# A change to a kernel

A Trainium2 kernel in raw Bass. Each change is traced through the code before it is run; then its result is given, and at the end why.

## The inputs

From the reference program:

~~~python
D_MODEL = 1024
BATCH = 1
SEQ = 512
DEPTH = 1
GRID_W = 64
CTX_LEN = 256
RET_HEADS = 8
RET_QK_DIM = 64
RET_V_DIM = 128
RET_QK_WIDTH = RET_HEADS * RET_QK_DIM
RET_V_WIDTH = RET_HEADS * RET_V_DIM
CHUNK = 128
ROPE_BASE = 10000.0
FOURIER_GROUPS = 4
FOURIER_GROUP_DIM = 128
FOURIER_WIDTH = FOURIER_GROUPS * FOURIER_GROUP_DIM
Q_OFF = 0
K_OFF = Q_OFF + RET_QK_WIDTH
V_OFF = K_OFF + RET_QK_WIDTH
G_OFF = V_OFF + RET_V_WIDTH
F_OFF = G_OFF + RET_V_WIDTH
IN_COLS = F_OFF + FOURIER_WIDTH
N_BRANCHES = 2
FFN_DIM = 2816
CONV_W = 3
N_MOD = 6
EPS = 1e-6
A_GROUPS = 8
A_WIDTH = 1024
A_GROUP_DIM = A_WIDTH // A_GROUPS
N_HEADS = 16
N_KV_HEADS = 4
HEAD_DIM = 64
B_WIDTH = N_HEADS * HEAD_DIM
KV_WIDTH = N_KV_HEADS * HEAD_DIM
WINDOW = 128
BLOCK = 128
N_EXPERTS = 16
CAPACITY_FACTOR = 2
D_EXPERT = 2048
OFF_U = 0
OFF_VA = OFF_U + A_WIDTH
OFF_Q = OFF_VA + A_WIDTH
OFF_K = OFF_Q + B_WIDTH
OFF_VB = OFF_K + KV_WIDTH
OFF_GATE = OFF_VB + KV_WIDTH
_drawn_inputs = setup_inputs
def setup_inputs(seed=0):
    out = dict(first_inputs(seed))
    for name, value in second_inputs(seed + 1).items():
        if name != "x":
            out[name + "_2"] = value
    return out
def setup_inputs(seed=0):
    import zlib
    import numpy as np
    out = dict(_drawn_inputs(seed))
    spreads = {}
    factors = {'b_mod': 4.787,
     'norm1_w': 4.223,
     'b_branch_gate': 8.0,
     'norm2_w': 3.28,
     'conv_b': 8.0,
     'ctx_2': 8.0,
     'c_ctx_2': 6.144,
     'b_ada_2': 5.752,
     'norm1_g_2': 8.0,
     'b_merge_gate_2': 8.0,
     'gmlp_ln_g_2': 8.0,
     'gmlp_ln_b_2': 8.0,
     'b_spatial_2': 8.0,
     'attn_sink_2': 8.0,
     'w_proj_b_2': 3.289,
     'norm2_g_2': 8.0}
    for name, (base, spread) in spreads.items():
        noise = np.random.default_rng([zlib.crc32(name.encode()), seed]).standard_normal(out[name].shape)
        drawn = base * np.exp(spread * noise) if base else spread * noise
        out[name] = __import__('jax').numpy.asarray(drawn.astype(out[name].dtype))
    for name, factor in factors.items():
        out[name] = (out[name] * factor).astype(out[name].dtype)
    return out
~~~

## The kernel

This version passes the check below. Parts that the changes do not touch are left out, as marked.

~~~python
from contextlib import ExitStack
import numpy as np
import concourse.bass as bass
from concourse import mybir
F32 = mybir.dt.float32
F32R = mybir.dt.float32r
ALU = mybir.AluOpType
ACT = mybir.ActivationFunctionType
AX = mybir.AxisListType
P = 128
D = 1024
KT = D // P
L = 512
TT = L // P
LC = 256
CT = LC // P
SLOTS = 6
RAW = 3
HIGH = 3
SLOT = 4096
EPS = 1e-6
H1, DK, DV = 8, 64, 128
FFN = 2816
FT = FFN // P
# ... lines 25 to 31 stand in the diff
PAIRS = NE // 2
FQ = DE // 512
STEPS = 4
PAIR_CHUNKS = 6 * STEPS
# ... lines 36 to 39 left out
CONST = {}
_n = 0
for _name, _w in (("ident", 128), ("swap1", 128), ("swap2", 128), ("mask", 256), ("iota", 64),
                  ("age", 4), ("modsel", 2), ("routesel", NE)):
    CONST[_name] = (_n, _n + _w)
# ... lines 45 to 50 stand in the diff
    def add(self, name, by, width=1):
        if width == 2 and len(self.units) % 2:
            self.units.append(None)
        i = len(self.tiles)
        assert name not in self.where, name
        nth = sum(1 for t in self.tiles if t[1] == by) + 1
        self.tiles.append((name, by, len(self.units), nth, width))
        self.where[name] = i
        self.units += [i] * width
    def bank(self, name):
        return self.tiles[self.where[name]][2] % 8
    def before(self, name):
        _, _, u, _, w = self.tiles[self.where[name]]
        need = {}
        for v in range(u, u + w):
            for back in range(v - 8, -1, -8):
                if self.units[back] is not None:
                    _, by, _, nth, _ = self.tiles[self.units[back]]
# ... lines 69 to 71 left out
def plan_banks():
# ... lines 73 to 171 left out
    rope("q2", 8)
# ... lines 173 to 177 left out
    for t in range(TT):
        b.add(("vb", t), "A")
    for i in range(2):
# ... lines 181 to 194 stand in the diff
    norm("n4")
    b.add("routeT", "A")
    b.add("router", "D")
# ... lines 198 to 209 left out
def build_two_blocks(nc, x, c, ctx, c_ctx, w_mod, b_mod, norm1_w, w_in, ret_decay_f, ret_decay_b,
# ... lines 211 to 218 left out
    with es:
        def sb(name, *shape):
            return es.enter_context(nc.sbuf_tensor(name, [P, *shape], F32))
# ... lines 222 to 225 left out
        slots, slots_r = zip(*(two_types(f"weights{i}", SLOT) for i in range(SLOTS)))
# ... lines 227 to 235 left out
        small = sb("small", 160)
        ps = es.enter_context(nc.psum_tensor("ps", [P, 8 * 512], F32))
        def const(name):
            a, b = CONST[name]
            return cst[:, a:b]
        ident = const("ident")
        eps_col = small[:, 0:1]
        def at(off, *dims, rounded=False):
            n = int(np.prod(dims))
            assert off + n <= AW, (off, n)
            v = (arena_r if rounded else arena)[:, off:off + n]
            if len(dims) == 2:
                v = v.rearrange("p (a b) -> p a b", a=dims[0])
            if len(dims) == 3:
                v = v.rearrange("p (a b c) -> p a b c", a=dims[0], b=dims[1])
            if len(dims) == 4:
                v = v.rearrange("p (a b c d) -> p a b c d", a=dims[0], b=dims[1], c=dims[2])
            return v
        def slot(i, k):
            return slots[i % SLOTS][:, :].rearrange("p (k n) -> p k n", k=k)
        names = """landed0 landed1 landed2 landed3 landed4 landed5 chunk_free tile_full freed_a freed_d consts_in
            vecs_in bcast_in dve_chain pool_chain ones_ready silu_ready mods_ready high_ready low_ready
# ... lines 258 to 265 stand in the diff
        FREED = {"A": S["freed_a"], "D": S["freed_d"]}
        def tile(name):
            w = banks.tiles[banks.where[name]][4]
            k = banks.bank(name)
            return ps[:, k * 512:k * 512 + 512 * w]
        filled = []
        def claim(pe, name):
            for by, count in banks.before(name):
                pe.wait_ge(FREED[by], count)
            return tile(name)
        def fill(name, last):
            assert banks.where[name] == len(filled), name
            filled.append(name)
            last.then_inc(S["tile_full"], 1)
        def wait_full(eng, name):
            eng.wait_ge(S["tile_full"], banks.where[name] + 1)
            return tile(name)
        evacuated = {"A": 0, "D": 0}
        def free(name, by, last):
            _, b, _, nth, _ = banks.tiles[banks.where[name]]
            evacuated[by] += 1
            assert b == by and nth == evacuated[by], name
            if last is None:
                nc.vector.sem_inc(FREED[by], 1)
            else:
                last.then_inc(FREED[by], 1)
        def wait_freed(eng, name):
            _, by, _, nth, _ = banks.tiles[banks.where[name]]
            eng.wait_ge(FREED[by], nth)
# ... lines 295 to 356 left out
        gate_split = split.index(chunk_at["m2", "gate", "a", 0])
        def high_slot(i):
            return HIGH + i % 2
        def next_splits(issued, name):
            n = chunk_at[name]
            ahead = [i for i, m in enumerate(split) if m > n][:1]
            upto = ahead[0] + 1 if ahead and split[ahead[0]] <= n + 2 else len([m for m in split if m <= n])
# ... lines 364 to 453 left out
        q2 = at(4096, KT, L)
        kdup = at(8192, NKV, L)
        krot = at(10240, 2, L)
        rope_cs2 = at(11264, 2, L)
        raw2 = at(12288, 2, L)
# ... lines 459 to 470 stand in the diff
        xe = at(12288, KT, P)
        y_sb = at(13312, D)
        rt_work = at(15360, L)
# ... lines 474 to 476 left out
        aff = at(17408, TT, NE)
# ... lines 478 to 484 left out
        decay = small[:, 8:24]
        sink = small[:, 24:40]
        ea = small[:, 64:80]
# ... lines 488 to 498 stand in the diff
            sp.dma_start(cst[:, :], consts).then_inc(S["consts_in"], 16)
            rows = [
                (0, V1["c"], c), (0, V1["c_ctx"], c_ctx), (0, V1["norm1"], norm1_w), (0, V1["norm2"], norm2_w),
# ... lines 502 to 512 left out
            for k, v in enumerate((ret_decay_f[0], ret_decay_b[0])):
                sp.dma_start(small[:, 8 + 8 * k:16 + 8 * k], v.partition_broadcast(P)).then_inc(S["bcast_in"], 16)
            sp.dma_start(small[:, 24:40], attn_sink_2[0].partition_broadcast(P)).then_inc(S["bcast_in"], 16)
# ... lines 516 to 531 left out
            def load(it, m):
# ... lines 533 to 538 left out
                sp.dma_start(slots[m % SLOTS][:, :], src).then_inc(S[f"landed{m % SLOTS}"], 16)
# ... lines 540 to 556 left out
        def _(pe):
# ... lines 558 to 811 left out
            for cc in range(TT):
                pe.wait_ge(S["ln_ready"], cc + 1)
                for g in range(NG):
                    t = claim(pe, ("mix", g)) if cc == 0 else tile(("mix", g))
                    last = pe.matmul(t[:, cc * P:(cc + 1) * P], va[:, cc, g * P:(g + 1) * P], ws_t[:, g, :],
                                     start=True, stop=True)
                    if cc == TT - 1:
                        fill(("mix", g), last)
            roped("q2", ("in2", 4), 0, 4, "swap2", raw2)
            roped("q2", ("in2", 5), 4, 4, "swap2", raw2, first=lambda: swap("q2", 3, "swap2", raw2))
            swap("q2", 7, "swap2", raw2)
            roped("k2", ("in2", 6), 0, 2, "swap2", raw2)
            swap("k2", 1, "swap2", raw2)
            token_tiles(("in2", 6), [("vb", t) for t in range(TT)], h_parts, c0=256, width=256)
# ... lines 826 to 877 stand in the diff
            pe.wait_ge(S["router_in"], 16)
            r = claim(pe, "routeT")
            for k in range(KT):
# ... lines 881 to 884 left out
            fill("routeT", last)
            r = claim(pe, "router")
# ... lines 887 to 894 left out
            pe.wait_ge(S["aff_ready"], 1)
# ... lines 896 to 899 left out
            pe.wait_ge(S["rank_ready"], 1)
# ... lines 901 to 904 left out
            pe.wait_ge(S["wsel_ready"], TT - 2)
# ... lines 906 to 925 left out
            def widen(it, j, first, full):
                wa, wb = expert_chunk(it, first + 2 * j, 2), expert_chunk(it, first + 2 * j + 1, 2)
                b0 = 0 if first == 0 else 4
# ... lines 929 to 992 left out
        def _(act_e):
# ... lines 994 to 1009 left out
            def norm_affine(m, dst, width, a, shift, high=None, nth=None):
                for k in range(KT + 1):
                    if k < KT:
                        act_e.wait_ge(S["scaled"], KT * m + k + 1)
                        A(dst[:, k, 0:width], dst[:, k, 0:width], ACT.Identity, bias=shift(k), scale=a(k)).then_inc(
# ... lines 1015 to 1017 left out
            def round_h(nth, k, high, src):
                act_e.wait_ge(S["h_plain"], KT * nth + k + 1)
                A(high(k, 0, src.shape[2]), src[:, k, :], ACT.Copy).then_inc(S["h_rounded"], 1)
            issued = [0]
            def prepare(name):
                for i in next_splits(issued, name):
# ... lines 1024 to 1027 left out
                    A(slots_r[high_slot(i)][:, 0:n], slots[sl][:, 0:n], ACT.Copy).then_inc(S["high_ready"], 1)
# ... lines 1029 to 1042 left out
            def branch_highs(tag, p):
                for k in range(branches[tag][p][1]):
                    A((h_high, h_low)[p][:, k, :], branch_views[tag][p][:, k, :], ACT.Copy).then_inc(
                        S["branch_high"], 1)
            def merge_gates(tag, vi):
                for i, (kind, part, nq) in enumerate(MERGE):
                    prepare((tag, kind, part, nq))
                    if kind == "gate":
                        first = 8 if (tag == "m1") == (part == "a") else 0
                        for n in range(4):
                            col = V1["b_gate"] + first + 4 * nq + n
                            copy_out((tag, "gate", part, nq, n), merge_views[tag]["ab".index(part)][:, 4 * nq + n, :],
                                     ACT.Sigmoid, bias=cols[:, vi, col:col + 1])
                    if i == 3:
                        if tag == "m1":
                            wait_freed(act_e, ("z", FG - 1))
                        else:
                            act_e.wait_ge(S["ya_ready"], NG)
                        branch_highs(tag, 0)
                    if i == 4:
# ... lines 1063 to 1069 stand in the diff
                        for k in range(KT):
                            act_e.wait_ge(S["merged_ready"], (0 if tag == "m1" else KT) + k + 1)
                            A(h_high[:, k, :], merge_views[tag][0][:, k, :], ACT.Copy).then_inc(S["merged_high"], 1)
                    if tag == "m1":
# ... lines 1074 to 1095 left out
            A(ea, decay, ACT.Exp).then_inc(S["decay_exp"], 1)
            act_e.wait_ge(S["decay_ready"], 1)
            for d in range(2):
                for t in range(CT):
                    c0 = CONST["age"][0] + 2 * d + t
                    A(ctxw[:, d, t, :], lg[:, 8 * d:8 * d + 8], ACT.Exp, scale=cst[:, c0:c0 + 1]).then_inc(
# ... lines 1102 to 1112 left out
            def decayed_queries(j):
# ... lines 1114 to 1116 left out
                A(qdec[:, 0, :], tpos, ACT.Exp, scale=qcol[:, 0, j:j + 1]).then_inc(S["table_in"], 1)
                A(qdec[:, 1, :], tpos, ACT.Exp, scale=qcol[:, 1, j:j + 1],
                  bias=qcol[:, 2, j:j + 1]).then_inc(S["table_in"], 1)
            def decay_table(h):
                if h >= 2:
                    wait_freed(act_e, ("s", h - 2, TT - 1))
                tb, c0, c1 = table[:, h % 2, :], (TT - 1) * P, TT * P
# ... lines 1124 to 1126 left out
                A(tb[:, c0:c1], tb[:, c0:c1], ACT.Exp).then_inc(S["table_exp"], 1)
# ... lines 1128 to 1170 left out
            def round_act(k):
                act_e.wait_ge(S["act_ready"], k + 1 if k < FT - 2 else FT)
                A(act_high(k), act[:, k, :], ACT.Copy).then_inc(S["act_high"], 1)
            for j in range(UPN):
                prepare(("up", j))
                for n in range(4):
                    f = 2 * j + n % 2 + (FT if n >= 2 else 0)
                    t = wait_full(act_e, ("up", j, n))
                    if j:
                        act_e.wait_ge(S["act_ready"], 2 * (j - 1) + 1 + n % 2)
                    A(conv[:, n, :], t, ACT.Identity, bias=cols[:, 2, 44 + f:45 + f],
                      scale=cols[:, 1, 44 + f:45 + f]).then_inc(S["conv_mid"], 1)
                for n in range(2):
                    wait_freed(act_e, ("up", j, n))
                    A(gelu_a[:, n, :], conv[:, n, :], ACT.Gelu_apprx_tanh).then_inc(S["gelu_ready"], 1)
# ... lines 1186 to 1211 left out
            for hh in range(2):
                prepare(("in2", 2 + hh))
                for t in range(TT):
                    copy_out(("va", hh, t), va[:, t, hh * 512:(hh + 1) * 512], ACT.Gelu_apprx_tanh)
                    if hh:
                        act_e.wait_ge(S["ln_stats"], t + 1)
                        A(stats[:, t, 14:15], stats[:, t, 13:14], ACT.Sqrt, bias=eps_col).then_inc(S["ln_root"], 1)
            for i in range(2):
                copy_out(("ws", i), ws_t[:, 4 * i:4 * i + 4, :].rearrange("p a b -> p (a b)"))
            for i in range(8):
                if i % 4 == 0:
                    prepare(("in2", 4 + i // 4))
                rope_raw("q2", i, 8 + i, raw2, HD ** -0.5)
# ... lines 1225 to 1229 left out
            act_e.wait_ge(S["q_ready"], 18)
            for t in range(TT):
                copy_out(("vb", t), vb[:, t, :], width=256)
# ... lines 1233 to 1261 stand in the diff
                    wait_spent(act_e, split[gate_split - 2])
                    wait_full(act_e, ("vc2", CT - 1))
                c = slice(q * SLOT // 4, (q + 1) * SLOT // 4)
                last = A(slots_r[high_slot(gate_split)][:, c], slots[split[gate_split] % RAW][:, c], ACT.Copy)
# ... lines 1266 to 1287 stand in the diff
                copy_out(("wt", q), wsel_t[:, q, :])
            def keep_gathered(it):
                for hh in range(2):
                    act_e.wait_ge(S["xe_full"], 2 * it + hh + 1)
                    A(xe[:, 4 * hh:4 * hh + 4, :].rearrange("p a b -> p (a b)"),
                      ps[:, (6 + hh) * 512:(7 + hh) * 512], ACT.Copy).then_inc(S["xe_ready"], 1)
            keep_gathered(0)
            for it in range(PAIRS):
                free_before = LOOP_FREE + it * PAIR_CHUNKS
                for n in range(FQ):
# ... lines 1298 to 1301 left out
                    A(hmid[:, n * 512:(n + 1) * 512], ps[:, n * 512:(n + 1) * 512], ACT.Silu).then_inc(
                        S["silu_done"], 1)
                for n in range(FQ):
                    act_e.wait_ge(S["hmt_full"], FQ * it + n + 1)
                    A(hmid_t[:, 4 * n:4 * n + 4, :].rearrange("p a b -> p (a b)"),
                      ps[:, n * 512:(n + 1) * 512], ACT.Copy).then_inc(S["hmt_ready"], 1)
# ... lines 1308 to 1310 left out
                for hh in range(2):
                    A(y_sb[:, hh * 512:(hh + 1) * 512], ps[:, (4 + hh) * 512:(5 + hh) * 512],
                      ACT.Copy).then_inc(S["y_ready"], 1)
# ... lines 1314 to 1318 left out
        def _(ve):
            chained = [0]
            def link(ins):
                chained[0] += 1
                ins.then_inc(S["dve_chain"], 1)
                ve.wait_ge(S["dve_chain"], chained[0])
# ... lines 1325 to 1327 left out
            def prepare(name):
                for i in next_splits(issued, name):
                    sl, n = split[i] % RAW, split_words(i)
                    ve.wait_ge(S["high_ready"], i + 1)
                    ve.tensor_tensor(slots_r[sl][:, 0:n], slots[sl][:, 0:n],
                                     slots_r[high_slot(i)][:, 0:n].bitcast(F32), ALU.subtract).then_inc(
# ... lines 1334 to 1387 left out
                free(name, "D", ve.tensor_tensor(dst.rearrange("p (h e) -> p h e", e=DV), t,
                                                 wide(negmean[:, 4:8].unsqueeze(2), P, 4, DV), ALU.add))
# ... lines 1390 to 1413 left out
                        free(name, "D", ve.tensor_tensor(v, t, v, ALU.mult))
# ... lines 1415 to 1427 left out
                    free(name, "D", ve.scalar_tensor_tensor(xT[:, n, :], t, cc[:, gate + n, 0:1], xT[:, n, :],
                                                            ALU.mult, ALU.add))
# ... lines 1430 to 1487 left out
            free("S", "D", ve.tensor_copy(state[:, :, :, :].rearrange("p d j e -> p (d j e)"), t))
# ... lines 1489 to 1520 left out
            for j in range(UPN):
                prepare(("up", j))
                for n in range(4):
                    f = 2 * j + n % 2 + (FT if n >= 2 else 0)
                    ve.wait_ge(S["conv_mid"], 4 * j + n + 1)
# ... lines 1526 to 1532 left out
                for n in range(2):
                    ve.wait_ge(S["gelu_ready"], 2 * j + n + 1)
                    ve.tensor_tensor(act[:, 2 * j + n, :], gelu_a[:, n, :], conv[:, 2 + n, :],
                                     ALU.mult).then_inc(S["act_ready"], 1)
# ... lines 1537 to 1560 left out
            for t in range(TT):
# ... lines 1562 to 1565 left out
                ve.bn_aggr(stats[:, t, 12:14], stats[:, t, 0:12]).then_inc(S["ln_stats"], 1)
                ve.wait_ge(S["ln_stats"], t + 1)
# ... lines 1568 to 1570 left out
                ve.wait_ge(S["ln_root"], t + 1)
                link(ve.reciprocal(stats[:, t, 14:15], stats[:, t, 14:15]))
                ve.scalar_tensor_tensor(va[:, t, :], va[:, t, :], stats[:, t, 14:15], ln_rows[:, 1, :],
                                        ALU.mult, ALU.add).then_inc(S["ln_ready"], 1)
            for g in range(NG):
                t = wait_full(ve, ("mix", g)).rearrange("p (c q) -> p c q", q=P)
                if g >= 2:
                    ve.wait_ge(S["ya_ready"], g - 1)
# ... lines 1579 to 1581 left out
            ve.wait_ge(S["ya_ready"], NG)
            for i in range(8):
                if i % 4 == 0:
                    prepare(("in2", 4 + i // 4))
                rope_sum("q2", i, 8 + i, rope_cs2, rsin2, rcos2, q2[:, i, :])
# ... lines 1587 to 1589 left out
                rope_sum("k2", i, 16 + i, rope_cs2, rsin2, rcos2, krot[:, i, :])
            ve.wait_ge(S["q_ready"], 18)
            for kv in range(NKV):
                for o in (0, 64):
# ... lines 1594 to 1599 stand in the diff
                    for o in (0, 64):
# ... lines 1601 to 1637 stand in the diff
                c = slice(q * SLOT // 4, (q + 1) * SLOT // 4)
                last = ve.tensor_tensor(slots_r[sl][:, c], slots[sl][:, c],
                                        slots_r[high_slot(gate_split)][:, c].bitcast(F32), ALU.subtract)
# ... lines 1641 to 1656 stand in the diff
            r = wait_full(ve, "router")[:, 0:TT * NE].rearrange("p (t e) -> p t e", e=NE)
            top = rt_small[:, 0:TT]
# ... lines 1659 to 1668 stand in the diff
                S["aff_ready"], 1)
            free("affT", "D", ve.tensor_copy(aff_t[0:NE, :], wait_full(ve, "affT")[0:NE, :]))
            wait_freed(ve, "affT")
            src = aff_t[0:NE, :]
            for i in range(CAP // 8):
                link(ve.max(top8[0:NE, :], src))
                link(ve.match_replace(out=rt_work[0:NE, :], in_to_replace=top8[0:NE, :], in_values=src,
                                      imm_value=-1.0))
                src = rt_work[0:NE, :]
            link(ve.tensor_tensor(chosen[0:NE, :], rt_work[0:NE, :], aff_t[0:NE, :], ALU.not_equal))
            link(ve.tensor_tensor_scan(rank[0:NE, :], chosen[0:NE, :], chosen[0:NE, :], 0.0, ALU.add, ALU.bypass))
            link(ve.tensor_tensor(rank[0:NE, :], rank[0:NE, :], chosen[0:NE, :], ALU.mult))
            ve.tensor_scalar(rank[0:NE, :], rank[0:NE, :], -1.0, None, ALU.add).then_inc(S["rank_ready"], 1)
# ... lines 1682 to 1689 left out
            ve.wait_ge(S["sel_ready"], TT)
            for t in range(2, TT):
                ve.tensor_tensor(wsel[:, t, :].rearrange("p (e j) -> p e j", e=NE),
                                 sel[:, t, :].rearrange("p (e j) -> p e j", e=NE),
                                 wide(aff[:, t, :].unsqueeze(2), P, NE, CAP), ALU.mult).then_inc(
                                     S["wsel_ready"], 1)
            for q in range(1, PAIRS, 2):
                free(("wt", q), "D", ve.tensor_copy(wsel_t[:, q, :], wait_full(ve, ("wt", q))))
            def add_scattered(it, b0):
                for d in range(KT):
                    ve.wait_ge(S["sc_full"], KT * it + d + 1)
                    b = b0 + d % 4
                    ve.scalar_tensor_tensor(xT[:, d, :], ps[:, b * 512:(b + 1) * 512],
                                            mod_cols2[:, 40 + d, 0:1], xT[:, d, :],
                                            ALU.mult, ALU.add).then_inc(S["x_added"], 1)
            for it in range(PAIRS):
                if it:
                    add_scattered(it - 1, 4)
                for n in range(FQ):
# ... lines 1709 to 1713 left out
                    ve.tensor_tensor(hmid[:, n * 512:(n + 1) * 512], hmid[:, n * 512:(n + 1) * 512],
                                     ps[:, (4 + n) * 512:(5 + n) * 512], ALU.mult).then_inc(S["hm_ready"], 1)
            add_scattered(PAIRS - 1, 0)
            for k in range(KT):
                w = cols[:, 3, V1["final"] + k:V1["final"] + k + 1]
                ve.wait_ge(S["x_added"], KT * (PAIRS - 1) + k + 1)
                ve.tensor_scalar(hT[:, k, :], xT[:, k, :], w, None, ALU.mult).then_inc(S["scaled"], 1)
            wait_freed(ve, "nf2")
            wait_full(ve, ("n4", "wide"))
            ve.reciprocal(recip[:, 0:TT], root[:, 0:TT]).then_inc(S["recip_ready"], 1)
            ve.wait_ge(S["recip_ready"], len(norm_tags))
            for t in range(TT):
                free(("ot", t, 1), "D", ve.tensor_scalar(out_sb[:, t, 512:1024], wait_full(ve, ("ot", t, 1)),
                                                         recip[:, t:t + 1], None, ALU.mult))
        @block.gpsimd
        def _(po):
# ... lines 1730 to 1733 left out
            def rope_cosines(tag, i, g, cs, rawbuf, rcosbuf):
# ... lines 1735 to 1737 left out
                po.tensor_tensor(rcosbuf[:, i % 2, :], rawbuf[:, i % 2, :], cs[:, 0, :], ALU.mult).then_inc(
# ... lines 1739 to 1749 left out
            def table_argument(h):
                if h >= 2:
                    wait_freed(po, ("s", h - 2, TT - 1))
                c0, c1 = (TT - 1) * P, TT * P
# ... lines 1754 to 1789 left out
                        po.tensor_tensor(a[:, k, :], a[:, k, :], b[:, k, :], ALU.add).then_inc(S["merged_ready"], 1)
# ... lines 1791 to 1824 left out
def shape_constants():
# ... lines 1826 to 1842 left out
    mask = np.zeros((P, 2, P), f)
# ... lines 1844 to 1854 left out
    row, col = (t // 64).astype(f), (t % 64).astype(f)
# ... lines 1856 to 1891 left out
~~~

## The check

Each version is built for the chip and then run in the instruction-level simulator with its race detector on. The run must end, and the outputs must be finite and agree with the reference within bounds. A version can fail by a data race, a semaphore race, a deadlock, NaN or inf, wrong values, a read of memory that it has not written, or a refusal by the build. The simulator fills memory that was never written with NaN and refuses most reads of bytes that still belong to an earlier tile.

## Change 1, to the kernel above

~~~diff
--- before.py
+++ after.py
@@ -25,7 +25,7 @@
 UPN = FFN // 256
 FG = 4
 NH, NKV, HD = 16, 4, 64
-LAG = 2
+UNITS = NKV * TT
 NG = 8
 AW = 18100
 NE, DE, CAP = 16, 2048, 64
@@ -45,6 +45,16 @@
     _n += _w
 NCONST = _n
 MERGE = [(kind, part, nq) for kind in ("gate", "proj") for part in "ab" for nq in range(2)]
+def window(i):
+    n = i % TT
+    b0, b1 = max(n - 1, 0), min(n + 2, TT)
+    return i // TT, n, b0, b1, b1 - b0 + CT
+def masked(n):
+    return [(0, 0)] * (n > 0) + [(min(n, 1) + 1, 1)] * (n < TT - 1)
+ACT_TURNS = 3
+def turns_before(i, by):
+    return sum(min(window(j)[4], ACT_TURNS) if by == "A" else max(window(j)[4] - ACT_TURNS, 0)
+               for j in range(i))
 class Banks:
     def __init__(self):
         self.tiles, self.where, self.units = [], {}, []
@@ -181,14 +191,6 @@
         b.add(("kc2", i), "D")
     for t in range(CT):
         b.add(("vc2", t), "A")
-    for i in range(NH * TT + LAG):
-        if i < NH * TT:
-            b.add(("as", i), "A", 2)
-        if i >= LAG:
-            if (i - LAG) % 4 == 1 and i > LAG + 1:
-                b.add(("pv", (i - LAG) // 4 - 1), "D")
-            b.add(("at", i - LAG), "A", 2)
-    b.add(("pv", NH * TT // 4 - 1), "D")
     merge("m2")
     for n in range(KT):
         b.add(("out2", n), "D")
@@ -258,8 +260,9 @@
             loads_turn wsel_half merged_high merged_low branch_high branch_low act_high act_low h_plain
             h_rounded h4_ready sq_ready recip_ready scaled h_ready rope_cos rope_in q_ready kw_ready
             decay_ready qdec_ready dist_in table_in table_arg table_exp table_ready o_square g_ready
-            merged_ready conv_mid gelu_ready act_ready ln_ready ln_stats ln_root ya_ready row_max exp_done
-            p_scaled sink_exp kdup_ready router_in aff_ready rank_ready sel_ready wsel_ready
+            merged_ready conv_mid gelu_ready act_ready ln_ready ln_stats ln_root ya_ready exp_done
+            kdup_ready mask_ready as_full nm_ready sink_arg sink_exp at_full at_kept_a at_kept_d
+            r_ready pv_full pv_free row_ready aff_exp router_in aff_ready rank_ready sel_ready wsel_ready
             xe_full xe_ready gate_full up_full silu_done hm_ready hmt_full hmt_ready y_ready sc_full x_added
             stored decay_exp stage2_in""".split()
         S = {n: es.enter_context(nc.semaphore(n)) for n in names}
@@ -459,12 +462,15 @@
         rcos2 = at(13312, 2, L)
         rsin2 = at(16384, 2, L)
         vb = at(11264, TT, NKV * HD)
-        kcdup = at(12288, NKV, LC)
-        vcx = at(10240, CT, NKV * HD)
-        NPB = 3
-        prob2 = at(13312, NPB, 640)
-        prob_ts = [at(15232, 5, 4, P), slots[high_slot(gate_split - 1)][:, 0:5 * 4 * P].rearrange(
-            "p (a b c) -> p a b c", a=5, b=4)]
+        kcdup = at(10240, NKV, LC)
+        vcx = at(12288, CT, NKV * HD)
+        spare, spare_r = slots[high_slot(gate_split - 1)], slots_r[high_slot(gate_split - 1)]
+        PW = 5 * P
+        probs2 = [at(15360 + PW * j, PW) for j in range(4)] + [spare[:, 4 * PW + PW * j:5 * PW + PW * j]
+                                                               for j in range(2)]
+        prob_ts = [at(12800, 4 * PW), spare[:, 0:4 * PW]]
+        mask_r = spare_r[:, 6 * PW:6 * PW + 2 * P].rearrange("p (m s) -> p m s", m=2)
+        ident_r = at(17920, P, rounded=True)
         h2_tok = at(0, TT, D)
         sel = at(4096, TT, D)
         wsel_t = at(8192, PAIRS, L)
@@ -488,11 +494,11 @@
         lg = small[:, 80:96]
         qcol = small[:, 96:108].rearrange("p (a b) -> p a b", a=3)
         ctxw = small[:, 112:144].rearrange("p (d t h) -> p d t h", d=2, t=CT)
-        neg_m = small[:, 144:148]
-        den = small[:, 148:152]
-        sink_e = small[:, 152:156]
+        nsink = small[:, 64:80]
+        neg_m, den, sink_e, rden, sink_t = (small[:, 80 + 8 * j:88 + 8 * j].rearrange("p (b r) -> p b r", b=2)
+                                            for j in range(5))
+        tops = small[:, 120:124].rearrange("p (b g) -> p b g", b=2)
         negmean = at(17536, 8)
-        row_top = at(17792, 4)
         block = es.enter_context(nc.Block())
         @block.sync
         def _(sp):
@@ -826,52 +832,94 @@
             pe.wait_ge(S["h_ready"], 5 * KT)
             feature_tiles(("in2", 6), [("kc2", i) for i in range(2)], hc2_parts, width=LC)
             token_tiles(("in2", 6), [("vc2", t) for t in range(CT)], hc2_parts, c0=256, width=256)
-            def item(i):
-                kv, n, r = i // 16, (i // 4) % 4, i % 4
-                return kv, n, r, max(n - 1, 0), min(n + 2, TT)
-            def att_scores(i):
-                kv, n, r, b0, b1 = item(i)
-                h = 4 * kv + r
-                o = 64 * (h % 2)
-                t = claim(pe, ("as", i))
-                lq = q2[o:o + 64, h // 2, n * P:(n + 1) * P]
-                pe.matmul(t[:, 512 - (b1 - b0) * P:512], lq, kdup[o:o + 64, kv, b0 * P:b1 * P],
-                          start=True, stop=True)
-                fill(("as", i), pe.matmul(t[:, 512:512 + LC], lq, kcdup[o:o + 64, kv, :],
-                                          start=True, stop=True))
-            def att_turn(i):
-                _, _, _, b0, b1 = item(i)
-                pe.wait_ge(S["p_scaled"], i + 1)
-                t = claim(pe, ("at", i))
-                nb = b1 - b0 + CT
-                o = (3 - (b1 - b0)) * P
+            def att_scores(i, p):
+                kv, n, b0, b1, nb = window(i)
+                w = (b1 - b0) * P
+                if i:
+                    pe.wait_ge(S["exp_done"], 4 * (i - 1) + 2 * p + 2)
+                heads = [(64 * g, 3 * 512 * p + g * nb * P) for g in range(2)]
+                for o, c in heads:
+                    pe.matmul(ps[:, c:c + w], q2[o:o + 64, 2 * kv + p, n * P:(n + 1) * P],
+                              kdup[o:o + 64, kv, b0 * P:b1 * P], start=True, stop=False)
+                for o, c in heads:
+                    if len(masked(n)) == 2:
+                        t = ps[:, c:c + w].rearrange("p (b s) -> p b s", s=P)[:, 0:3:2, :]
+                        pe.matmul(t, ident_r, mask_r, start=False, stop=True)
+                    else:
+                        (b, m), = masked(n)
+                        pe.matmul(ps[:, c + b * P:c + b * P + P], ident_r, mask_r[:, m, :],
+                                  start=False, stop=True)
+                for j in range(2):
+                    for o, c in heads:
+                        lq = q2[o:o + 64, 2 * kv + p, n * P:(n + 1) * P]
+                        if (c + w) // 512 == (c + w + P) // 512:
+                            if j == 0:
+                                last = pe.matmul(ps[:, c + w:c + w + LC], lq, kcdup[o:o + 64, kv, :],
+                                                 start=True, stop=True)
+                        else:
+                            last = pe.matmul(ps[:, c + w + j * P:c + w + (j + 1) * P], lq,
+                                             kcdup[o:o + 64, kv, j * P:(j + 1) * P], start=True, stop=True)
+                last.then_inc(S["as_full"], 1)
+            def att_turn(i, u):
+                nb = window(i)[4]
+                if u >= nb:
+                    return
+                pe.wait_ge(S["exp_done"], 4 * i + (4 * u + 3) // nb + 1)
+                if u >= 2 and u - 2 < ACT_TURNS:
+                    pe.wait_ge(S["at_kept_a"], turns_before(i, "A") + u - 1)
+                elif u >= 2:
+                    pe.wait_ge(S["at_kept_d"], turns_before(i, "D") + u - 1 - ACT_TURNS)
+                elif u == 0 and i:
+                    pe.wait_ge(S["at_kept_a"], turns_before(i, "A"))
+                    pe.wait_ge(S["at_kept_d"], turns_before(i, "D"))
+                elif u == 1 and i >= 2:
+                    pe.wait_ge(S["pv_free"], i - 1)
+                t = ps[:, (6 + u % 2) * 512:(7 + u % 2) * 512]
+                for x in range(4):
+                    r, b = divmod(4 * u + x, nb)
+                    last = pe.transpose(t[:, x * P:(x + 1) * P],
+                                        probs2[(4 * i + r) % 6][:, b * P:(b + 1) * P], ident)
+                last.then_inc(S["at_full"], 1)
+            def att_values(i):
+                kv, n, b0, b1, nb = window(i)
+                pe.wait_ge(S["at_kept_a"], turns_before(i + 1, "A"))
+                pe.wait_ge(S["at_kept_d"], turns_before(i + 1, "D"))
+                if i + 1 < UNITS:
+                    pe.wait_ge(S["at_kept_d"], turns_before(i + 1, "D") + 1)
+                t = ps[:, 7 * 512:8 * 512]
+                pt = prob_ts[i % 2][:, 0:4 * nb * P].rearrange("p (a g b q) -> p g b a q", a=2, g=2, b=nb)
                 for b in range(nb):
-                    last = pe.transpose(t[:, b * P:(b + 1) * P],
-                                        prob2[:, i % NPB, o + b * P:o + (b + 1) * P], ident)
-                fill(("at", i), last)
-            def att_values(g):
-                kv, n, _, b0, b1 = item(4 * g)
-                wait_freed(pe, ("at", 4 * g + 3))
-                t = claim(pe, ("pv", g))
-                nb = b1 - b0 + CT
-                for b in range(nb):
-                    vals = (vb[:, b0 + b, :] if b < b1 - b0 else vcx[:, b - (b1 - b0), :])
-                    for par in range(2):
-                        last = pe.matmul(t[64 * par:64 * par + 64, 0:256].rearrange("p (a q) -> p a q", a=2),
-                                         vals[:, kv * HD:(kv + 1) * HD], prob_ts[g % 2][:, b, par:4:2, :],
-                                         start=(b == 0), stop=(b == nb - 1))
-                fill(("pv", g), last)
+                    vals = vb[:, b0 + b, :] if b < b1 - b0 else vcx[:, b - (b1 - b0), :]
+                    for g in range(2):
+                        pe.matmul(t[64 * g:64 * g + 64, 0:256].rearrange("p (a q) -> p a q", a=2),
+                                  vals[:, kv * HD:(kv + 1) * HD], pt[:, g, b, :, :],
+                                  start=(b == 0), stop=(b == nb - 1))
+                pe.wait_ge(S["r_ready"], i + 1)
+                for a in range(2):
+                    for g in range(2):
+                        r = 2 * a + g
+                        last = pe.matmul(t[64 * g:64 * g + 64, 256 + a * P:256 + (a + 1) * P],
+                                         rden[:, i % 2, r:r + 1].broadcast_to([P, 64]), ident,
+                                         start=True, stop=True)
+                last.then_inc(S["pv_full"], 1)
             pe.wait_ge(S["kdup_ready"], 1)
+            pe.wait_ge(S["mask_ready"], 2)
             wait_freed(pe, ("kc2", 1))
             wait_freed(pe, ("vc2", CT - 1))
-            for i in range(NH * TT + LAG):
-                if i < NH * TT:
-                    att_scores(i)
-                if i >= LAG:
-                    if (i - LAG) % 4 == 1 and i > LAG + 1:
-                        att_values((i - LAG) // 4 - 1)
-                    att_turn(i - LAG)
-            att_values(NH * TT // 4 - 1)
+            for i in range(UNITS + 2):
+                if i < UNITS:
+                    att_scores(i, 0)
+                if 0 < i <= UNITS:
+                    att_turn(i - 1, 0)
+                    att_turn(i - 1, 1)
+                if i < UNITS:
+                    att_scores(i, 1)
+                if 0 < i <= UNITS:
+                    for u in range(2, 5):
+                        att_turn(i - 1, u)
+                if i >= 2:
+                    att_values(i - 2)
+            pe.wait_ge(S["pv_free"], UNITS)
             merge("m2")
             out_proj("out2", "m2", 6, "n4")
             norm(6, "n4", L, k0=6)
@@ -1063,7 +1111,7 @@
                         if tag == "m1":
                             act_e.wait_ge(S["g_ready"], KT)
                         else:
-                            wait_freed(act_e, ("pv", NH * TT // 4 - 1))
+                            act_e.wait_ge(S["pv_free"], UNITS)
                         branch_highs(tag, 1)
                     if i == 7:
                         wait_full(act_e, (tag, "proj", "a", 1, 3))
@@ -1233,29 +1281,32 @@
             act_e.wait_ge(S["kdup_ready"], 1)
             for t in range(CT):
                 copy_out(("vc2", t), vcx[:, t, :], width=256)
-            def widths(i):
-                n = (i // 4) % 4
-                return (2 if n in (0, 3) else 3) * P
-            def att_exp(i):
-                h = 4 * (i // 16) + i % 4
-                w = widths(i)
-                act_e.wait_ge(S["row_max"], i + 1)
-                t = tile(("as", i))
-                if i >= NPB:
-                    wait_full(act_e, ("at", i - NPB))
-                if i >= 4:
-                    act_e.wait_ge(S["p_scaled"], i - 3)
-                free(("as", i), "A", A(prob2[:, i % NPB, 384 - w:640], t[:, 512 - w:768], ACT.Exp,
-                                       bias=neg_m[:, i % 4:i % 4 + 1], accum_out=den[:, i % 4:i % 4 + 1]))
-                A(sink_e[:, i % 4:i % 4 + 1], sink[:, h:h + 1], ACT.Exp,
-                  bias=neg_m[:, i % 4:i % 4 + 1]).then_inc(S["sink_exp"], 1)
-            def att_keep(i):
-                nb = widths(i) // P + CT
-                if i % 4 == 0 and i >= 8:
-                    wait_full(act_e, ("pv", i // 4 - 2))
-                t = wait_full(act_e, ("at", i))
-                free(("at", i), "A", A(prob_ts[i // 4 % 2][:, 0:nb, i % 4, :],
-                                       t[:, 0:nb * P].rearrange("p (b q) -> p b q", b=nb), ACT.Copy))
+            A(ident_r, ident, ACT.Copy).then_inc(S["mask_ready"], 1)
+            A(mask_r, const("mask").rearrange("p (m s) -> p m s", m=2), ACT.Copy).then_inc(S["mask_ready"], 1)
+            def att_exp(i, p):
+                kv, n, _, _, nb = window(i)
+                act_e.wait_ge(S["nm_ready"], 2 * i + p + 1)
+                for g in range(2):
+                    r = 2 * p + g
+                    c = 3 * 512 * p + g * nb * P
+                    j = 4 * i + r
+                    if j >= 6:
+                        before, rb = divmod(j - 6, 4)
+                        nbb = window(before)[4]
+                        upto = (rb * nbb + nbb - 1) // 4 + 1
+                        act_e.wait_ge(S["at_full"], sum(window(x)[4] for x in range(before)) + upto)
+                    if i >= 2:
+                        act_e.wait_ge(S["r_ready"], i - 1)
+                    A(probs2[j % 6][:, 0:nb * P], ps[:, c:c + nb * P], ACT.Exp,
+                      bias=neg_m[:, i % 2, r:r + 1], accum_out=den[:, i % 2, r:r + 1]).then_inc(S["exp_done"], 1)
+            def att_sink(i):
+                act_e.wait_ge(S["sink_arg"], i + 1)
+                act_e.wait_ge(S["exp_done"], 4 * i + 4)
+                A(sink_e[:, i % 2, :], sink_t[:, i % 2, :], ACT.Exp).then_inc(S["sink_exp"], 1)
+            def att_keep(i, u):
+                act_e.wait_ge(S["at_full"], sum(window(x)[4] for x in range(i)) + u + 1)
+                A(prob_ts[i % 2][:, 512 * u:512 * u + 512], ps[:, (6 + u % 2) * 512:(7 + u % 2) * 512],
+                  ACT.Copy).then_inc(S["at_kept_a"], 1)
             def gate_high(q):
                 if q == 0:
                     landed(act_e, order[split[gate_split]])
@@ -1266,22 +1317,25 @@
                 if q == 3:
                     last.then_inc(S["high_ready"], 1)
             issued[0] = gate_split + 1
-            for i in range(NH * TT + LAG):
+            for i in range(UNITS + 1):
+                if i:
+                    for u in range(ACT_TURNS):
+                        att_keep(i - 1, u)
+                if i < UNITS:
+                    att_exp(i, 0)
+                    att_exp(i, 1)
+                    att_sink(i)
                 if 2 <= i < 6:
                     gate_high(i - 2)
-                if i < NH * TT:
-                    att_exp(i)
-                if i >= LAG:
-                    att_keep(i - LAG)
-            wait_full(act_e, ("pv", NH * TT // 4 - 1))
+            act_e.wait_ge(S["pv_full"], UNITS)
             merge_gates("m2", 3)
             for nq in range(2):
                 prepare(("out2", nq))
             norm_squares(6, "n4", xT, L, lambda k: wait_freed(act_e, ("out2", k)))
             norm_affine(6, hT, L, lambda k: scale_a[:, 2, k:k + 1], lambda k: mod_cols2[:, 24 + k, 0:1])
             copy_out("routeT", rt_work)
-            act_e.wait_ge(S["row_max"], NH * TT + 1)
-            A(aff[:, :, :], aff[:, :, :], ACT.Exp).then_inc(S["exp_done"], 1)
+            act_e.wait_ge(S["row_ready"], 1)
+            A(aff[:, :, :], aff[:, :, :], ACT.Exp).then_inc(S["aff_exp"], 1)
             for t in range(TT):
                 copy_out(("ht", t, 0), h2_tok[:, t, 0:512])
             for q in range(0, PAIRS, 2):
@@ -1594,6 +1648,7 @@
                     last = ve.tensor_copy(kdup[o:o + 64, kv, :],
                                           krot[64 * (kv % 2):64 * (kv % 2) + 64, kv // 2, :])
             last.then_inc(S["kdup_ready"], 1)
+            ve.wait_ge(S["kdup_ready"], 1)
             for i in range(2):
                 t = wait_full(ve, ("kc2", i))
                 for kv in (2 * i, 2 * i + 1):
@@ -1601,37 +1656,40 @@
                         last = ve.tensor_copy(kcdup[o:o + 64, kv, :],
                                               t[64 * (kv % 2):64 * (kv % 2) + 64, 0:LC])
                 free(("kc2", i), "D", last)
-            mask_rows = const("mask").rearrange("p (m s) -> p m s", m=2)
-            def att_max(i):
-                n, h = (i // 4) % 4, 4 * (i // 16) + i % 4
-                w = (2 if n in (0, 3) else 3) * P
-                t = wait_full(ve, ("as", i))
-                if n == 0:
-                    v, m = t[:, 384:512], mask_rows[:, 1, :]
-                elif n == 3:
-                    v, m = t[:, 256:384], mask_rows[:, 0, :]
-                else:
-                    v, m = t[:, 128:512].rearrange("p (b s) -> p b s", s=P)[:, 0:3:2, :], mask_rows
-                link(ve.tensor_tensor(v, v, m, ALU.add))
-                link(ve.tensor_reduce(row_top[:, 0:1], t[:, 512 - w:768], AX.X, ALU.max))
-                if i >= 4:
-                    ve.wait_ge(S["sink_exp"], i - 3)
-                ve.tensor_scalar(neg_m[:, i % 4:i % 4 + 1], row_top[:, 0:1], sink[:, h:h + 1], -1.0,
-                                 ALU.max, ALU.mult).then_inc(S["row_max"], 1)
-            def att_scale(i):
-                n = (i // 4) % 4
-                w = (2 if n in (0, 3) else 3) * P
-                c0 = i % 4
+            link(ve.tensor_scalar(nsink, sink, -1.0, None, ALU.mult))
+            def att_max(i, p):
+                kv, _, _, _, nb = window(i)
+                c, h = 3 * 512 * p, 4 * kv + 2 * p
+                ve.wait_ge(S["as_full"], 2 * i + p + 1)
+                link(ve.tensor_reduce(tops[:, p, :],
+                                      ps[:, c:c + 2 * nb * P].rearrange("p (g s) -> p g s", g=2), AX.X, ALU.max))
+                if i >= 2:
+                    ve.wait_ge(S["sink_exp"], i - 1)
+                ve.scalar_tensor_tensor(neg_m[:, i % 2, 2 * p:2 * p + 2], tops[:, p, :], -1.0, nsink[:, h:h + 2],
+                                        ALU.mult, ALU.min).then_inc(S["nm_ready"], 1)
+                if p:
+                    ve.wait_ge(S["nm_ready"], 2 * i + 2)
+                    ve.tensor_tensor(sink_t[:, i % 2, :], neg_m[:, i % 2, :], sink[:, 4 * kv:4 * kv + 4],
+                                     ALU.add).then_inc(S["sink_arg"], 1)
+            def att_recip(i):
                 ve.wait_ge(S["sink_exp"], i + 1)
-                link(ve.tensor_tensor(row_top[:, 1:2], den[:, c0:c0 + 1], sink_e[:, c0:c0 + 1], ALU.add))
-                link(ve.reciprocal(row_top[:, 2:3], row_top[:, 1:2]))
-                p = prob2[:, i % NPB, 384 - w:640]
-                ve.tensor_scalar(p, p, row_top[:, 2:3], None, ALU.mult).then_inc(S["p_scaled"], 1)
-            def att_out(g):
-                kv, n = g // 4, g % 4
-                t = wait_full(ve, ("pv", g))
-                free(("pv", g), "D", ve.tensor_copy(q2[:, 2 * kv:2 * kv + 2, n * P:(n + 1) * P],
-                                                    t[:, 0:256].rearrange("p (a q) -> p a q", a=2)))
+                if i >= 2:
+                    ve.wait_ge(S["pv_full"], i - 1)
+                link(ve.tensor_tensor(rden[:, i % 2, :], den[:, i % 2, :], sink_e[:, i % 2, :], ALU.add))
+                ve.reciprocal(rden[:, i % 2, :], rden[:, i % 2, :]).then_inc(S["r_ready"], 1)
+            def att_keep(i, u):
+                if u >= window(i)[4]:
+                    return
+                ve.wait_ge(S["at_full"], sum(window(x)[4] for x in range(i)) + u + 1)
+                ve.tensor_copy(prob_ts[i % 2][:, 512 * u:512 * u + 512],
+                               ps[:, (6 + u % 2) * 512:(7 + u % 2) * 512]).then_inc(S["at_kept_d"], 1)
+            def att_out(i):
+                kv, n = window(i)[:2]
+                t = ps[:, 7 * 512:8 * 512].rearrange("p (m a q) -> p m a q", m=2, a=2)
+                v = q2[:, 2 * kv:2 * kv + 2, n * P:(n + 1) * P]
+                ve.wait_ge(S["pv_full"], i + 1)
+                link(ve.tensor_copy(v, t[:, 0, :, :]))
+                ve.tensor_tensor(v, v, t[:, 1, :, :], ALU.mult).then_inc(S["pv_free"], 1)
             def gate_low(q):
                 sl = split[gate_split] % RAW
                 ve.wait_ge(S["high_ready"], gate_split + 1)
@@ -1641,16 +1699,21 @@
                 if q == 3:
                     last.then_inc(S["low_ready"], 1)
             issued[0] = gate_split + 1
-            for i in range(NH * TT + LAG):
-                if 7 <= i < 11:
-                    gate_low(i - 7)
-                if i < NH * TT:
-                    att_max(i)
-                if 0 < i <= NH * TT:
-                    att_scale(i - 1)
-                if (i - LAG) % 4 == 2 and i > LAG + 2:
-                    att_out((i - LAG) // 4 - 1)
-            att_out(NH * TT // 4 - 1)
+            for i in range(UNITS + 2):
+                if 0 < i <= UNITS:
+                    att_recip(i - 1)
+                if i < UNITS:
+                    att_max(i, 0)
+                if 0 < i <= UNITS:
+                    att_keep(i - 1, 3)
+                if i < UNITS:
+                    att_max(i, 1)
+                if 0 < i <= UNITS:
+                    att_keep(i - 1, 4)
+                if i >= 2:
+                    att_out(i - 2)
+                if 6 <= i < 10:
+                    gate_low(i - 6)
             merged_tiles("m2")
             projected("out2", mod_cols2)
             norm_scale(6, "n4", xT, hT, L)
@@ -1659,10 +1722,10 @@
             link(ve.tensor_reduce(top, r, AX.X, ALU.max))
             free("router", "D", ve.tensor_tensor(aff, r, wide(top.unsqueeze(2), P, TT, NE), ALU.subtract))
             wait_freed(ve, "router")
-            ve.sem_inc(S["row_max"], 1)
+            ve.sem_inc(S["row_ready"], 1)
             for t in range(TT):
                 free(("ht", t, 1), "D", ve.tensor_copy(h2_tok[:, t, 512:1024], wait_full(ve, ("ht", t, 1))))
-            ve.wait_ge(S["exp_done"], 1)
+            ve.wait_ge(S["aff_exp"], 1)
             link(ve.tensor_reduce(rt_small[:, 4:8], aff, AX.X, ALU.add))
             link(ve.reciprocal(rt_small[:, 4:8], rt_small[:, 4:8]))
             ve.tensor_tensor(aff, aff, wide(rt_small[:, 4:8].unsqueeze(2), P, TT, NE), ALU.mult).then_inc(
~~~

### Trace

**Step 1, the hunks in order.**
- `LAG` is replaced by `UNITS = NKV * TT` = 16. `window`, `masked` and `turns_before` are new.
- The bank plan loses the `as`, `at` and `pv` tiles.
- Semaphores: `row_max` and `p_scaled` go, and twelve names arrive.
- Arena: `kcdup` moves to 10240 and `vcx` to 12288. `prob_ts[0]` is at 12800, `probs2` is at 15360 plus part of a spare weight slot, `mask_r` is in the spare slot, and `ident_r` is at 17920.
- `small`: columns 64 to 124 are reused.
- PE: scores go to banks 0-2 (p=0) and 3-5 (p=1), transposes to banks 6/7, and values plus reciprocals to bank 7.
- ACT: the exp, sink and keep loops and the merge waits are rewritten.
- DVE: a `kdup_ready` wait is added, and max, recip, keep and out are rewritten. The router semaphores are renamed.

**Step 2, space.** `prob_ts[0]` covers 12800..15360, `probs2[0..3]` 15360..17920 and `ident_r` 17920..18048, under `AW` = 18100. `vb` is 11264..12288, `vcx` 12288..12800 and `kcdup` 10240..11264, so none overlap. The spare slot holds 2560 + 1280 + 256 = 4096 words, exactly `SLOT`. In `small`, the five pairs cover 80..120 and `tops` 120..124. With `nsink` at 64..80, they overlay `ea`, `lg`, `qcol` and `ctxw`, whose visible uses are first-block decay work. Words 17796..18048 of the arena were not in the old attention layout. Other names there may stand in left-out lines, and no printed one reaches them.

**Step 3, reused bytes.** Does `kcdup` destroy `krot` while it is read? `ve.wait_ge(S["kdup_ready"], 1)` precedes the first `kcdup` copy. Does `vcx` land on a live `raw2`? ACT waits `kdup_ready`, which follows `q_ready` 18. `mask_r` goes into the high slot of split `gate_split-1`. ACT writes it after both `vc2` copies, and `vc2` full follows every printed `in2` 6 matmul, since matmuls complete in program order. PE waits `mask_ready` 2 before using either operand.

**Step 4, score geometry.**
- n=0 gives nb=4, w=256, and heads at 0 and 512. Both context parts fit: 256//512 = 384//512, and 768//512 = 896//512.
- n=1 gives nb=5, w=384, and heads at 0 and 640. Head 0's context is split, 384..512 and 512..640. Head 1 has its window at 640..1024 in bank 1 and its context at 1024..1280 in bank 2. No matmul crosses a bank.
- With j=1 `last` is head 0's second part, the final instruction issued.
- Masks: n=0 gives (1,1), n=3 gives (0,0), and n=1,2 give (0,0),(2,1), which match the blocks the old code masked.

**Step 5, written bits.** Could a `start=True` break a group? The Trainium skill's PSUM page says a starting matmul clears bits over its bank, not data. Head 0's window is in bank 0 and head 1's in bank 1. Both masks accumulate before any context matmul starts. Head 0's later start in bank 1 finds head 1's mask already added. Some window columns never see `stop=True`, but that page says the last flag has no observable effect on hardware.

The two heads use row tiles 0 and 64. Neighbouring half-height matmuls write banks 0/1, 0/2 or 2/1, never one bank together, and full-height masks stand between head 1's window and head 0's part in bank 1. The mask product is ident.T @ mask = mask. Its numbers stand in left-out lines. An infinite entry would give NaN against the zeros of ident, but no printed line shows one.

**Step 6, score reuse.** Scores (i,p) wait `exp_done` 4(i-1)+2p+2. For i=1 that is 2 for p=0 and 4 for p=1, so both readers of the pair are done, and DVE's reduction precedes the exps through `nm_ready`.

**Step 7, turns.** 4nb blocks make nb turns. For i=1, nb=5, u=4 the last head is 19//5 = 3, so the wait is for 8 exps. Bank 6 at u=2 waits A+1, bank 7 at u=3 waits A+2, and u=4 waits A+3. Turn (i,0) waits for all earlier keeps. Turn (i,1) writes bank 7, last used by values(i-2), and waits `pv_free` i-1, which is that unit's release.

Does values(i) find bank 7 drained of unit i+1? Its u=1 keep was waited for by turn u=3, and its u=3 keep is the `+ 1` on `at_kept_d`. For i=15 the extra wait is skipped, since no unit follows.

**Step 8, probability rings.** Head j reuses j-6. For i=2, r=0, j-6=2: unit 0, nb 4, 11//4+1 = 3 turns. For r=2, j-6=4: unit 1, nb 5, 4//4+1 = 2 turns, so the wait is 4+2 = 6. Head 0 of unit 1 ends in its second turn, as needed. `prob_ts[i % 2]` is overwritten only after `at_full` for turn (i,u), issued behind values(i-2) on PE.

**Step 9, statistics.** `neg_m` and `sink_t` reuse waits `sink_exp` i-1. `den` and `sink_e` reuse waits `r_ready` i-1. `rden` reuse waits `pv_full` i-1. Each names unit i-2. `min(-top, -sink)` equals -max(top, sink). The chained reduce and the `nm_ready` 2i+2 wait separate DVE's dependent reads.

**Step 10, a cycle?**
- In middle trip i=5, PE issues scores(5,0), turns (4,0) and (4,1), scores(5,1), the remaining turns, then values(3).
- ACT keeps unit 4's turns 0-2 before any exp of unit 5. Those turns need only unit 4's exps, earlier keeps and `pv_free` 3, released by att_out(2) in DVE trip 4.
- DVE's recip(4) needs `pv_full` 3, from PE trip 4. Keep(4,3) needs turn 3, which itself waits on unit 4's exps and ACT keeps. Values(3) then obtains its D count.
- `gate_low` starts at DVE trip 6, after ACT's `gate_high(3)` in trip 5.
- The last trips i=16,17 drain turns of 15 and values 14, 15. No cycle appears.

**Step 11, values.** Block order r*nb+b with r=2a+g matches `(a g b q)`. Output partition 64g and column a match q2's head layout. The broadcast `rden` column times ident yields 1/den per query, repeated over 64 rows, in columns 256..512 after the value sums. `att_out` reads one PSUM tensor per instruction and links the copy before the multiply. The overwritten q2 block belongs to a unit whose scores are done.

**Step 12, hand-over.** At entry, the waits on the last `kc2` and `vc2` cover all earlier evacuations on both engines. At exit, PE waits `pv_free` 16, which implies every exp, keep and read. ACT waits `pv_full` 16 before writing the spare slot, and `pv_free` before reading q2. `row_ready` and `aff_exp` pair one to one in the printed lines. Removing tiles shifts the later banks modulo 8. Later claims adapt, but the expert loop's entry waits are left out.

**Step 13, weighing.** No printed line gives a fault. Leftover risks are the mask's values, the bank shift before the fixed-bank expert loop, and unseen arena names near 17920. The riskiest new access is values in bank 7 between two units' transposes, closed by the `at_kept_d` wait with `+ 1` and by `pv_free`. The forecast is that the version passes.

Verdict before the run: it passes the check (chance of passing: 77 in 100).

### Result

The version failed with a data race.

~~~text
PsumBankConflict: PSUM bank conflict (core 0): PE WRITE(ps) and the earlier PE WRITE(ps) both use PSUM bank 1, partitions 0-31, and nothing orders them: the earlier instruction is PE instruction #4848 and engine PE is only synchronized with PE instructions through #4840. PSUM collision: two Tensor Engine matmuls from different row tiles (stationary operands at SBUF partitions 64 and 0, tiling mode 64x128) write the same PSUM bank quadrant (partitions 0-127 and 0-127) without ordering. The PE array runs different row tiles of one tiling mode concurrently; on trn2 this is NRT error 1004 (PSUM_COLLISION) at 4 or more fp32 columns per matmul and silently wrong sums at 1-2 columns.
Prior Instruction I-6138 :  PE Matmult out=[dt.float32@ps_set+640:[[4096, 128], [1, 384]]] in=[dt.float32@arena_set+1166592:[[18100, 64], [1, 384]], dt.float32@arena_set+1162624:[[18100, 64], [1, 128]]] start_tensor_calc=True stop_tensor_calc=False tile_size=(64, 128) tile_position=(64, 0) 
Current Instruction I-6143 :  PE Matmult out=[dt.float32@ps_set+512:[[4096, 128], [1, 128]]] in=[dt.float32@arena_set+10368:[[18100, 64], [1, 128]], dt.float32@arena_set+4224:[[18100, 64], [1, 128]]] start_tensor_calc=True stop_tensor_calc=True tile_size=(64, 128) tile_position=(0, 0)  update:S[as_full]++1
~~~

## Why change 1 failed

Another version passed the same check. Against the failing version (the hunks that bear on the fault; 4 others are left out):

~~~diff
--- before.py
+++ after.py
@@ -261,7 +261,7 @@
             h_rounded h4_ready sq_ready recip_ready scaled h_ready rope_cos rope_in q_ready kw_ready
             decay_ready qdec_ready dist_in table_in table_arg table_exp table_ready o_square g_ready
             merged_ready conv_mid gelu_ready act_ready ln_ready ln_stats ln_root ya_ready exp_done
-            kdup_ready mask_ready as_full nm_ready sink_arg sink_exp at_full at_kept_a at_kept_d
+            kdup_ready mask_ready as_half as_full nm_ready sink_arg sink_exp at_full at_kept_a at_kept_d
             r_ready pv_full pv_free row_ready aff_exp router_in aff_ready rank_ready sel_ready wsel_ready
             xe_full xe_ready gate_full up_full silu_done hm_ready hmt_full hmt_ready y_ready sc_full x_added
             stored decay_exp stage2_in""".split()
@@ -839,8 +839,9 @@
                     pe.wait_ge(S["exp_done"], 4 * (i - 1) + 2 * p + 2)
                 heads = [(64 * g, 3 * 512 * p + g * nb * P) for g in range(2)]
                 for o, c in heads:
-                    pe.matmul(ps[:, c:c + w], q2[o:o + 64, 2 * kv + p, n * P:(n + 1) * P],
-                              kdup[o:o + 64, kv, b0 * P:b1 * P], start=True, stop=False)
+                    local = pe.matmul(ps[:, c:c + w], q2[o:o + 64, 2 * kv + p, n * P:(n + 1) * P],
+                                      kdup[o:o + 64, kv, b0 * P:b1 * P], start=True, stop=False)
+                local.then_inc(S["as_half"], 1)
                 for o, c in heads:
                     if len(masked(n)) == 2:
                         t = ps[:, c:c + w].rearrange("p (b s) -> p b s", s=P)[:, 0:3:2, :]
@@ -851,15 +852,16 @@
                                   start=False, stop=True)
                 for j in range(2):
                     for o, c in heads:
-                        lq = q2[o:o + 64, 2 * kv + p, n * P:(n + 1) * P]
-                        if (c + w) // 512 == (c + w + P) // 512:
-                            if j == 0:
-                                last = pe.matmul(ps[:, c + w:c + w + LC], lq, kcdup[o:o + 64, kv, :],
-                                                 start=True, stop=True)
-                        else:
-                            last = pe.matmul(ps[:, c + w + j * P:c + w + (j + 1) * P], lq,
-                                             kcdup[o:o + 64, kv, j * P:(j + 1) * P], start=True, stop=True)
-                last.then_inc(S["as_full"], 1)
+                        whole = (c + w) // 512 == (c + w + P) // 512
+                        if whole and j:
+                            continue
+                        if j:
+                            pe.wait_ge(S["as_half"], 2 * i + p + 1)
+                        k0, k1 = j * P, LC if whole else (j + 1) * P
+                        last = pe.matmul(ps[:, c + w + k0:c + w + k1], q2[o:o + 64, 2 * kv + p, n * P:(n + 1) * P],
+                                         kcdup[o:o + 64, kv, k0:k1], start=True, stop=True)
+                        if k1 == LC:
+                            last.then_inc(S["as_full"], 1)
             def att_turn(i, u):
                 nb = window(i)[4]
                 if u >= nb:
@@ -886,6 +888,8 @@
                 pe.wait_ge(S["at_kept_d"], turns_before(i + 1, "D"))
                 if i + 1 < UNITS:
                     pe.wait_ge(S["at_kept_d"], turns_before(i + 1, "D") + 1)
+                else:
+                    pe.wait_ge(S["pv_free"], i)
                 t = ps[:, 7 * 512:8 * 512]
                 pt = prob_ts[i % 2][:, 0:4 * nb * P].rearrange("p (a g b q) -> p g b a q", a=2, g=2, b=nb)
                 for b in range(nb):
@@ -1660,7 +1665,7 @@
             def att_max(i, p):
                 kv, _, _, _, nb = window(i)
                 c, h = 3 * 512 * p, 4 * kv + 2 * p
-                ve.wait_ge(S["as_full"], 2 * i + p + 1)
+                ve.wait_ge(S["as_full"], 4 * i + 2 * p + 2)
                 link(ve.tensor_reduce(tops[:, p, :],
                                       ps[:, c:c + 2 * nb * P].rearrange("p (g s) -> p g s", g=2), AX.X, ALU.max))
                 if i >= 2:
~~~

The pair comes from `att_scores` with i=1, p=0 (nb=5, w=384). Head 1 starts at c=640. Its window matmul, I-6138, reads operands at partition 64 and writes 640..1024, which is bank 1. Head 0 starts at 0, so its context is split and the j=1 part, I-6143, writes 512..640, also bank 1, from row tile 0. The operand offsets agree: 4224 is q2 for n=1, and 10368 is `kcdup` plus 128. Between them come two full-height masks, then context parts in banks 0 and 2. No semaphore wait stands between them, and the message says PE is synchronized only through #4840 while the first is #4848.

The deciding rule is in the message and the Trainium skill's PSUM page: different row tiles must not write one bank at once, and software must order them. The repair increments `as_half` on head 1's window matmul and adds `pe.wait_ge(S["as_half"], 2 * i + p + 1)` before the j=1 part. That waits for completion, so it cures the pair.

The chip's result is unclear. A real overlap gives error 1004 here, since both write over 4 columns. Whether the masks, in another tiling mode, keep the two apart is open, and the TensorE page has matmuls completing in program order. Not run.

The trace in hindsight. Step 5 found the pair and dismissed it: "full-height masks stand between head 1's window and head 0's part in bank 1". Issue position was taken for ordering. The printed loop shows no `wait_ge` after the windows, and the cited PSUM page leaves row-tile ordering to software. Step 4 accepted one `as_full` on `last`, in row tile 0, while head 1's context ran in row tile 64. The repair counts both, though the TensorE page calls a single last increment sound.

Step 7 was also incomplete: "For i=15 the extra wait is skipped, since no unit follows" is true of the keep, but it overlooks what else the next unit supplied. Unit i+1's turn 1 normally waits `pv_free` i before values(i). For values(15) that turn is absent, and the last such wait was for 14. DVE's keep of unit 15 and `r_ready` 16 precede att_out(14) on DVE, and ACT's keeps do not wait for it, so PE may write bank 7 while att_out(14) reads it. Step 13's claim that the accesses to bank 7 are closed by the `at_kept_d` wait and by `pv_free` is therefore false for the last unit. By the PSUM page that collision harms a chip. It is not run, and the passing version adds `pe.wait_ge(S["pv_free"], i)` there.

To carry over. When packed outputs let matmuls of one tiling mode with operands at partitions 0 and 64 write the same PSUM bank quadrant, require a wait that covers the first write, or an explicit drain, between those writes; for the race detector, intervening matmuls are neither. When a loop's guard sits in the next unit's work, check what guards the last unit.
